# A change to a kernel

A Trainium2 kernel in Tile. Each change is traced through the code before it is run; then its result is given, and at the end why.

## The reference

~~~python
import jax, jax.numpy as jnp
from jax import lax
import numpy as np
D_MODEL = 2048
BATCH = 1
SEQ = 256
DEPTH = 2
CHUNK = 64
N_MIXERS = 2
N_HEADS = 16
HEAD_DIM = D_MODEL // N_HEADS
Q_BLOCK = 128
SGU_CHUNK = 128
SGU_WIDTH = D_MODEL
SGU_GROUPS = 16
SGU_GROUP_DIM = SGU_WIDTH // SGU_GROUPS
D_FF = 4 * D_MODEL
N_FOX = (DEPTH + 1) // 2
N_SGU = DEPTH // 2
EPS = 1e-6
NEG_INF = -1e30
kernel_name = "fox_gmlp_interleaved_hybrid"
def rmsnorm(x, g):
    xf = x.astype(jnp.float32)
    y = xf * lax.rsqrt(jnp.mean(xf * xf, axis=-1, keepdims=True) + EPS)
    return (y * g.astype(jnp.float32)).astype(x.dtype)
def forgetting_attention(h, w_in, b_f, g_q, g_k, w_out):
    B, S, _ = h.shape
    proj = h @ w_in
    q, k, v, f_logit = jnp.split(proj, [D_MODEL, 2 * D_MODEL, 3 * D_MODEL], axis=-1)
    q = q.reshape(B, S, N_HEADS, HEAD_DIM)
    k = k.reshape(B, S, N_HEADS, HEAD_DIM)
    v = v.reshape(B, S, N_HEADS, HEAD_DIM)
    q = rmsnorm(q, g_q).astype(jnp.float32) * (HEAD_DIM ** -0.5)
    k = rmsnorm(k, g_k).astype(jnp.float32)
    log_f = jax.nn.log_sigmoid((f_logit + b_f).astype(jnp.float32))
    c = jnp.cumsum(log_f, axis=1).transpose(0, 2, 1)
    outs = []
    for i in range(S // Q_BLOCK):
        q0 = i * Q_BLOCK
        kend = q0 + Q_BLOCK
        qb = q[:, q0:kend]
        kb = k[:, :kend]
        vb = v[:, :kend]
        s = jnp.einsum('bqhd,bkhd->bhqk', qb, kb)
        s = s + (c[:, :, q0:kend, None] - c[:, :, None, :kend])
        q_pos = q0 + jnp.arange(Q_BLOCK)
        k_pos = jnp.arange(kend)
        mask = k_pos[None, :] <= q_pos[:, None]
        s = jnp.where(mask[None, None], s, NEG_INF)
        p = jax.nn.softmax(s, axis=-1)
        outs.append(jnp.einsum('bhqk,bkhd->bqhd', p.astype(vb.dtype), vb))
    o = jnp.concatenate(outs, axis=1).reshape(B, S, D_MODEL)
    return o @ w_out
def spatial_gating(h, w_in, b_in, g_v, w_s, b_s, w_out):
    B, S, _ = h.shape
    uv = jax.nn.gelu(h @ w_in + b_in)
    u, v = jnp.split(uv, 2, axis=-1)
    n_chunks = S // SGU_CHUNK
    v = v.reshape(B, n_chunks, SGU_CHUNK, SGU_GROUPS, SGU_GROUP_DIM)
    v = rmsnorm(v, g_v)
    tril = jnp.tril(jnp.ones((SGU_CHUNK, SGU_CHUNK), dtype=bool))
    w_causal = jnp.where(tril[None], w_s, jnp.zeros_like(w_s))
    mixed = jnp.einsum('gts,bnsgd->bntgd', w_causal, v)
    mixed = mixed + b_s.T[None, None, :, :, None]
    gated = u * mixed.reshape(B, S, SGU_WIDTH)
    return gated @ w_out
def squared_relu_mlp(h, w1, w2):
    a = jax.nn.relu(h @ w1)
    return (a * a) @ w2
def setup_inputs(seed: int = 0) -> dict:
    key = jax.random.key(seed)
    ks = jax.random.split(key, 20)
    f32 = jnp.float32
    d_in = D_MODEL ** -0.5
    x = jax.random.normal(ks[0], (BATCH, SEQ, D_MODEL), f32)
    g_mix = 1.0 + 0.05 * jax.random.normal(ks[1], (DEPTH, D_MODEL), f32)
    g_mlp = 1.0 + 0.05 * jax.random.normal(ks[2], (DEPTH, D_MODEL), f32)
    fox_w_in = d_in * jax.random.normal(ks[3], (N_FOX, D_MODEL, 3 * D_MODEL + N_HEADS), f32)
    fox_b_f = jnp.linspace(2.0, 6.0, N_HEADS, dtype=f32)[None, :] + 0.1 * jax.random.normal(ks[4], (N_FOX, N_HEADS), f32)
    fox_g_q = 1.0 + 0.05 * jax.random.normal(ks[5], (N_FOX, HEAD_DIM), f32)
    fox_g_k = 1.0 + 0.05 * jax.random.normal(ks[6], (N_FOX, HEAD_DIM), f32)
    fox_w_out = d_in * jax.random.normal(ks[7], (N_FOX, D_MODEL, D_MODEL), f32)
    sgu_w_in = d_in * jax.random.normal(ks[8], (N_SGU, D_MODEL, 2 * SGU_WIDTH), f32)
    sgu_b_in = 0.02 * jax.random.normal(ks[9], (N_SGU, 2 * SGU_WIDTH), f32)
    sgu_g_v = 1.0 + 0.05 * jax.random.normal(ks[10], (N_SGU, SGU_GROUPS, SGU_GROUP_DIM), f32)
    sgu_w_s = 0.5 * SGU_CHUNK ** -0.5 * jax.random.normal(ks[11], (N_SGU, SGU_GROUPS, SGU_CHUNK, SGU_CHUNK), f32)
    sgu_b_s = 1.0 + 0.1 * jax.random.normal(ks[12], (N_SGU, SGU_GROUPS, SGU_CHUNK), f32)
    sgu_w_out = SGU_WIDTH ** -0.5 * jax.random.normal(ks[13], (N_SGU, SGU_WIDTH, D_MODEL), f32)
    mlp_w1 = d_in * jax.random.normal(ks[14], (DEPTH, D_MODEL, D_FF), f32)
    mlp_w2 = 0.5 * D_FF ** -0.5 * jax.random.normal(ks[15], (DEPTH, D_FF, D_MODEL), f32)
    return {"x": x, "g_mix": g_mix, "g_mlp": g_mlp,
            "fox_w_in": fox_w_in, "fox_b_f": fox_b_f, "fox_g_q": fox_g_q, "fox_g_k": fox_g_k, "fox_w_out": fox_w_out,
            "sgu_w_in": sgu_w_in, "sgu_b_in": sgu_b_in, "sgu_g_v": sgu_g_v, "sgu_w_s": sgu_w_s, "sgu_b_s": sgu_b_s, "sgu_w_out": sgu_w_out,
            "mlp_w1": mlp_w1, "mlp_w2": mlp_w2}
def reference(x, g_mix, g_mlp, fox_w_in, fox_b_f, fox_g_q, fox_g_k, fox_w_out,
              sgu_w_in, sgu_b_in, sgu_g_v, sgu_w_s, sgu_b_s, sgu_w_out, mlp_w1, mlp_w2):
    for i in range(DEPTH):
        h = rmsnorm(x, g_mix[i])
        j = i // N_MIXERS
        if i % N_MIXERS == 0:
            x = x + forgetting_attention(h, fox_w_in[j], fox_b_f[j], fox_g_q[j], fox_g_k[j], fox_w_out[j])
        else:
            x = x + spatial_gating(h, sgu_w_in[j], sgu_b_in[j], sgu_g_v[j], sgu_w_s[j], sgu_b_s[j], sgu_w_out[j])
        h = rmsnorm(x, g_mlp[i])
        x = x + squared_relu_mlp(h, mlp_w1[i], mlp_w2[i])
    return x
_drawn_inputs = setup_inputs
def setup_inputs(seed=0):
    import zlib
    import numpy as np
    out = dict(_drawn_inputs(seed))
    spreads = {}
    factors = {'fox_g_q': 3.941, 'fox_g_k': 4.481, 'sgu_b_in': 5.017, 'sgu_g_v': 6.966}
    for name, (base, spread) in spreads.items():
        noise = np.random.default_rng([zlib.crc32(name.encode()), seed]).standard_normal(out[name].shape)
        drawn = base * np.exp(spread * noise) if base else spread * noise
        out[name] = __import__('jax').numpy.asarray(drawn.astype(out[name].dtype))
    for name, factor in factors.items():
        out[name] = (out[name] * factor).astype(out[name].dtype)
    return out
~~~

## The kernel

This version passes the check below. Parts that the changes do not touch are left out, as marked.

~~~python
from contextlib import ExitStack
import concourse.bass as bass
import concourse.tile as tile
from concourse import mybir
from concourse.masks import make_identity
F32 = mybir.dt.float32
F32R = mybir.dt.float32r
AF = mybir.ActivationFunctionType
ALU = mybir.AluOpType
AX = mybir.AxisListType
P = 128
D = 2048
S = 256
NT = S // P
KB = D // P
HEADS = 16
HD = D // HEADS
DFF = 4 * D
NSL = 512
GH = 4
EPS = 1e-6
NEG_INF = -1e30
C_GMIX0, C_GMLP0, C_GMIX1, C_GMLP1 = 0, 16, 32, 48
# ... lines 24 to 52 stand in the diff
            self.nc.scalar.copy(out=hi[:, sl], in_=self.staged[i][:, sl])
    def split_lo(self, i):
        if i >= len(self.halves):
            return
        st, hi = self.staged[i], self.split[i][0]
        lo = self.split[i][1] = self.p_split.tile([P, HALF], F32R, name="w_lo")
        for sl in self.pieces(i):
            self.nc.vector.tensor_tensor(out=lo[:, sl], in0=st[:, sl], in1=hi[:, sl].bitcast(F32), op=ALU.subtract)
    def pieces(self, i):
        n = 2 if i < 2 else 1
        w = HALF // n
        return [slice(j * w, (j + 1) * w) for j in range(n)]
    def at(self, step, fn):
        self.tasks.setdefault(step, []).append(fn)
    def unit_x(self, chunks, opnd, done, by_token=False):
        nc = self.nc
        acc = []
        for c, src in enumerate(chunks):
            for h in range(2):
                i = len(self.halves)
                self.halves.append(src[:, h * HALF:(h + 1) * HALF])
                def work(i=i, k0=c * 4 + h * 2):
                    if not acc:
                        acc.extend(self.acc() for _ in range(NT))
                    hi, lo = self.split[i]
                    o = getattr(self, opnd)
                    order = [(k, t) for k in range(2) for t in range(NT)]
                    if by_token and k0 == KB - 2:
                        order.sort(key=lambda kt: kt[1])
                    for k, t in order:
                        kb = k0 + k
                        ws = slice(k * NSL, (k + 1) * NSL)
                        xh = o[:, kb, 0, t * P:(t + 1) * P]
                        xl = o[:, kb, 1, t * P:(t + 1) * P]
                        nc.tensor.matmul(out=acc[t], lhsT=xh, rhs=hi[:, ws], start=(kb == 0), stop=False)
                        nc.tensor.matmul(out=acc[t], lhsT=xh, rhs=lo[:, ws], start=False, stop=False)
                        nc.tensor.matmul(out=acc[t], lhsT=xl, rhs=hi[:, ws], start=False, stop=(kb == KB - 1))
                self.steps.append(work)
        last = len(self.steps) - 1
        self.at(last, lambda: done(acc, last))
        return last
    def mm_w(self, i, acc, kb, opnd):
        nc = self.nc
        hi, lo = self.split[i]
        o = getattr(self, opnd)
        ws = slice((kb % 8) * P, (kb % 8 + 1) * P)
        nc.tensor.matmul(out=acc, lhsT=hi[:, ws], rhs=o[:, kb, :, :].rearrange("p a s -> p (a s)"),
                         start=(kb == 0), stop=False)
        nc.tensor.matmul(out=acc[:, 0:S], lhsT=lo[:, ws], rhs=o[:, kb, 0, :], start=False, stop=(kb == KB - 1))
    def chunk_w(self, src, opnd, done):
        i = len(self.halves)
        self.halves += [src[:, 0:HALF], src[:, HALF:]]
        acc = []
        for h in range(2):
            def work(h=h):
                if not acc:
                    acc.append(self.acc())
                for kb in range(8 * h, 8 * h + 8):
                    self.mm_w(i + h, acc[0], kb, opnd)
            self.steps.append(work)
# ... lines 113 to 138 stand in the diff
        return self.p_aux.tile([P, NSL], F32, name="aux")
    def rsqrt(self, ss, n, inv, name):
        nc = self.nc
        v = self.small.tile([P, n], F32, name=name + "_v")
        r = self.small.tile([P, n], F32, name=name)
        nc.vector.tensor_scalar(out=v, in0=ss, scalar1=inv, scalar2=EPS, op0=ALU.mult, op1=ALU.add)
# ... lines 145 to 151 stand in the diff
        tot = self.small.tile([P, NT], F32, name="tot_" + key)
        self.nc.vector.tensor_reduce(out=tot, in_=ss, axis=AX.X, op=ALU.add)
        self.r[key] = self.rsqrt(tot, NT, 1.0 / D, "r_" + key)
    def h_init(self, i):
        for k in (2 * i, 2 * i + 1):
            self.put_scaled(self.xT[:, k * S:(k + 1) * S], C_GMIX0, k)
    def put_scaled(self, src, gcol, kb):
        nc = self.nc
        g = self.par[:, gcol + kb:gcol + kb + 1]
        hi, lo = self.H[:, kb, 0, :], self.H[:, kb, 1, :]
        nc.scalar.activation(out=hi, in_=src, func=AF.Copy, scale=g)
        nc.vector.scalar_tensor_tensor(out=lo, in0=src, scalar=g, in1=hi.bitcast(F32), op0=ALU.mult, op1=ALU.subtract)
    def put_parts(self, src, hi, lo):
        nc = self.nc
        nc.scalar.copy(out=hi, in_=src)
        nc.vector.tensor_tensor(out=lo, in0=src, in1=hi.bitcast(F32), op=ALU.subtract)
    def residual(self, n, acc, scale, out=False):
        nc = self.nc
        for t in range(NT):
            w = NSL // 2 if out and n == 3 else NSL
            for a in range(0, NSL, w):
                c0 = n * NSL + a
                xs, part = self.x[:, t, c0:c0 + w], acc[t][:, a:a + w]
                if scale is None:
                    nc.vector.tensor_tensor(out=xs, in0=part, in1=xs, op=ALU.add)
                else:
                    nc.vector.scalar_tensor_tensor(out=xs, in0=part, scalar=scale[:, t:t + 1], in1=xs,
                                                   op0=ALU.mult, op1=ALU.add)
                if out:
                    nc.sync.dma_start(out=self.out[t * P:(t + 1) * P, c0:c0 + w], in_=xs)
    def next_norm(self, n, step, gcol, key):
        nc = self.nc
        if n == 0:
            self.ss[key] = self.small.tile([P, NT, 4], F32, name="ss_" + key)
        for t in range(NT):
            self.square_sum(self.ss[key], t, n)
        def transposes():
            for i in range(2):
                ps = self.aux()
                for j in range(2):
                    f0 = (4 * n + 2 * i + j) * P
                    for t in range(NT):
                        nc.tensor.transpose(out=ps[:, j * S + t * P:j * S + (t + 1) * P],
                                            in_=self.x[:, t, f0:f0 + P], identity=self.ident)
                for j in range(2):
                    self.put_scaled(ps[:, j * S:(j + 1) * S], gcol, 4 * n + 2 * i + j)
            if n == 3:
                self.total_rsqrt(self.ss[key], key)
        return transposes
    def fox(self):
        nc, ins = self.nc, self.ins
        last = {}
        for g in range(4):
            for w in range(3):
                u = g * 3 + w
                src = [ins["fox_in"][u * 4 + c] for c in range(4)]
                done = (lambda acc, step, g=g, w=w: self.fox_qk(g, w, acc, step)) if w < 2 else (
                    lambda acc, step, g=g: self.fox_v(g, acc, step))
# ... lines 210 to 228 left out
    def alloc_a(self):
        self.A = self.p_a.tile([P, KB, 2, S], F32R, name="A")
# ... lines 231 to 241 left out
    def fox_f(self):
# ... lines 243 to 249 left out
        def parts():
# ... lines 251 to 253 left out
        def products():
            ps = self.aux()
# ... lines 256 to 260 left out
        def by_token():
            ps = self.zf = self.aux()
# ... lines 263 to 289 left out
    def fox_c(self):
# ... lines 291 to 293 left out
        ps = self.aux()
# ... lines 295 to 316 left out
    def fox_qk(self, g, w, acc, step):
# ... lines 318 to 333 left out
        def transposes():
            for hp in range(2):
                ps = self.aux()
# ... lines 337 to 355 left out
    def fox_scores(self, g, hp):
# ... lines 357 to 359 left out
        p0, p1 = self.aux(), self.aux()
# ... lines 361 to 374 left out
    def fox_softmax(self, g):
        nc, s = self.nc, self.s
        parts = (slice(0, P), slice(P, P + S))
# ... lines 378 to 392 left out
    def fox_pT(self, g, hp):
# ... lines 394 to 396 left out
        for h in (2 * hp, 2 * hp + 1):
            ps = self.aux()
            for b in range(3):
                nc.tensor.transpose(out=ps[:, b * P:(b + 1) * P], in_=self.s[:, h, b * P:(b + 1) * P],
                                    identity=self.ident)
            nc.scalar.copy(out=self.pT[:, h, :], in_=ps[:, 0:S + P])
    def fox_av(self, g, hp):
        nc = self.nc
        ps = self.aux()
        for j in range(2):
            h = 2 * hp + j
            nc.tensor.matmul(out=ps[:, j * S:(j + 1) * S], lhsT=self.v[:, 0, h * HD:(h + 1) * HD],
                             rhs=self.pT[:, h, 0:S], start=True, stop=False)
            nc.tensor.matmul(out=ps[:, j * S + P:(j + 1) * S], lhsT=self.v[:, 1, h * HD:(h + 1) * HD],
                             rhs=self.pT[:, h, S:S + P], start=False, stop=True)
        kb = g * GH + 2 * hp
        src = ps.rearrange("p (h s) -> p h s", s=S)
        self.put_parts(src, self.A[:, kb:kb + 2, 0, :], self.A[:, kb:kb + 2, 1, :])
    def out_proj(self, name, gcol, key):
        for n in range(4):
            def done(acc, step, n=n):
                self.residual(n, acc, None)
# ... lines 419 to 466 stand in the diff
    def sgu_load(self):
        nc = self.nc
        self.end_mix()
        self.sg = self.mix()
        self.wsT = self.sg.tile([P, 16, P], F32, name="wsT")
        nc.sync.dma_start(out=self.wsT, in_=self.ins["sgu_ws"])
# ... lines 473 to 489 stand in the diff
        bv = self.sg.tile([P, NSL], F32, name="bv")
        bs = self.sg.tile([P, 4, P], F32, name="bs")
        nc.scalar.dma_start(out=bv, in_=self.ins["sgu_bv"][n])
        nc.scalar.dma_start(out=bs, in_=self.ins["sgu_bs"][n])
        v = self.sg.tile([P, NT, 4, HD], F32, name="v_sg")
        sq = self.sg.tile([P, NT, 4, HD], F32, name="v_sq")
        for t in range(NT):
            vt = v[:, t].rearrange("p g d -> p (g d)")
            nc.vector.scalar_tensor_tensor(out=vt, in0=acc[t], scalar=r[:, t:t + 1], in1=bv, op0=ALU.mult,
                                           op1=ALU.add)
            nc.scalar.activation(out=vt, in_=vt, func=AF.Gelu_apprx_tanh)
        ss = self.small.tile([P, NT * 4], F32, name="ss_v")
        v8, sq8 = v.rearrange("p t g d -> p (t g) d"), sq.rearrange("p t g d -> p (t g) d")
        def norm1():
            nc.vector.tensor_tensor(out=sq8, in0=v8, in1=v8, op=ALU.mult)
            nc.vector.tensor_reduce(out=ss, in_=sq8, axis=AX.X, op=ALU.add)
            self.rv = self.rsqrt(ss, NT * 4, 1.0 / HD, "r_v")
        def norm2():
            nc.vector.tensor_tensor(out=sq8, in0=v8, in1=self.rv.unsqueeze(2).broadcast_to([P, NT * 4, HD]),
                                    op=ALU.mult)
        def mix():
            for gp in range(2):
                ps = self.aux()
                for j in range(2):
                    g = 2 * gp + j
                    for t in range(NT):
                        nc.tensor.matmul(out=ps[:, j * S + t * P:j * S + (t + 1) * P], lhsT=sq[:, t, g, :],
                                         rhs=self.wsT[:, 4 * n + g, :], start=True, stop=True)
                for j in range(2):
                    g = 2 * gp + j
                    gv = self.par[:, C_GV + 4 * n + g:C_GV + 4 * n + g + 1]
                    nc.vector.scalar_tensor_tensor(
                        out=self.mixT[:, 4 * n + g, :].rearrange("p (t s) -> p t s", t=NT),
                        in0=ps[:, j * S:(j + 1) * S].rearrange("p (t s) -> p t s", t=NT), scalar=gv,
                        in1=bs[:, g, :].unsqueeze(1).broadcast_to([P, NT, P]), op0=ALU.mult, op1=ALU.add)
        self.at(step + 1, norm1)
        self.at(step + 3, norm2)
# ... lines 527 to 533 stand in the diff
        nc.vector.tensor_tensor(out=a, in0=a, in1=self.rb, op=ALU.mult)
        def gelu():
            nc.scalar.activation(out=a, in_=a, func=AF.Gelu_apprx_tanh, bias=self.par[:, C_BU + kb:C_BU + kb + 1])
        def gate():
            nc.vector.tensor_tensor(out=a, in0=a, in1=self.mixT[:, kb, :], op=ALU.mult)
        def parts():
            self.put_parts(a, self.A[:, kb, 0, :], self.A[:, kb, 1, :])
        self.at(step + 1, gelu)
        self.at(step + 2, gate)
        self.at(step + 3, parts)
    def run(self):
        tc, nc, ins = self.tc, self.nc, self.ins
        with ExitStack() as ctx:
            pool = lambda name, bufs, **kw: ctx.enter_context(tc.tile_pool(name=name, bufs=bufs, **kw))
            const = pool("const", 1)
            self.p_stage = pool("stage", STAGE_BUFS)
            self.p_split = pool("split", SPLIT_BUFS)
            self.small = pool("small", 1)
            self.tmp = pool("tmp", 2)
            dram = pool("dram", 1, space=bass.MemoryType.DRAM)
            self.p_acc = pool("acc", 4, space=bass.MemoryType.PSUM)
            self.p_aux = pool("aux", 4, space=bass.MemoryType.PSUM)
            self.p_a = pool("a", 1)
            mix = ctx.enter_context(ExitStack())
            self.mix = lambda: mix.enter_context(tc.tile_pool(name="mix", bufs=1))
            self.end_mix = mix.close
            self.att = self.mix()
            self.ss, self.r = {}, {}
            self.H = const.tile([P, KB, 2, S], F32R, name="H")
            self.x = const.tile([P, NT, D], F32, name="x_res")
            self.par = const.tile([P, N_PAR], F32, name="par")
            self.c_dram = dram.tile([HEADS, S], F32, name="c_dram")
            self.ident = const.tile([P, P], F32, name="ident")
            self.tri = const.tile([P, P], F32, name="tri")
# ... lines 568 to 573 stand in the diff
            self.sgu()
            self.mlp(1, "mlp1", None, None)
            with tc.manual_schedule():
                nc.gpsimd.dma_start(out=self.par, in_=ins["par"])
                xT = self.xT = self.p_a.tile([P, 2 * KB * S], F32, name="A")
# ... lines 579 to 585 stand in the diff
                warm = self.aux()
                for i in range(4):
                    nc.tensor.matmul(out=warm[:, 0:2 * P], lhsT=self.UO[:, 0:P], rhs=self.UO, start=True, stop=True)
                make_identity(nc, self.ident)
                nc.gpsimd.memset(self.tri, 0.0)
                nc.gpsimd.affine_select(out=self.tri, in_=self.tri, compare_op=ALU.is_ge, fill=NEG_INF, base=0,
# ... lines 592 to 598 stand in the diff
                    self.split_hi(i)
                    self.split_lo(i)
                nc.vector.tensor_scalar(out=self.gq, in0=self.par[:, C_GQ:C_GQ + 1], scalar1=float(HD) ** -0.5,
                                        scalar2=None, op0=ALU.mult)
                self.split_hi(SPLIT_AHEAD)
# ... lines 604 to 614 stand in the diff
                        fn()
                    i += 1
def _x_chunks(w):
    n = w.shape[1] // NSL
    v = w.reshape(4, 4, P, n, NSL).transpose(3, 0, 2, 1, 4)
    return v.reshape(n * 4, P, 4 * NSL)
# ... lines 621 to 626 stand in the diff
    wi = i["fox_w_in"][0]
    qkv = wi[:, :3 * D].reshape(D, 3, 4, NSL).transpose(0, 2, 1, 3).reshape(D, 3 * D)
    sw, sb = i["sgu_w_in"][0], i["sgu_b_in"][0]
    par = [cols(i["g_mix"][0]), cols(i["g_mlp"][0]), cols(i["g_mix"][1]), cols(i["g_mlp"][1]),
           cols(i["fox_g_q"][0]), cols(i["fox_g_k"][0]), cols(i["sgu_g_v"][0]), cols(sb[:D]),
           np.broadcast_to(i["fox_b_f"][0], (P, HEADS))]
    x = i["x"][0]
    a = {
        "x": x.reshape(NT, P, D).transpose(1, 0, 2).reshape(P, NT * D),
        "xT": x.T.reshape(KB, P, S).transpose(1, 0, 2).reshape(P, KB * S),
        "par": np.concatenate(par, axis=1),
        "fox_in": _x_chunks(qkv),
# ... lines 639 to 645 stand in the diff
        "sgu_ws": i["sgu_w_s"][0].transpose(2, 0, 1),
        "sgu_bv": np.broadcast_to(sb[D:].reshape(4, 1, NSL), (4, P, NSL)),
        "sgu_bs": np.broadcast_to(i["sgu_b_s"][0].reshape(4, 1, 4, P), (4, P, 4, P)),
    }
    return {k: np.ascontiguousarray(v) for k, v in a.items()}
def kernel(**inputs):
    import numpy as np
    import concourse.bacc as bacc
    from concourse.bass_utils import run_bass_kernel_spmd
    laid = _lay_out({k: np.asarray(v) for k, v in inputs.items()})
    nc = bacc.Bacc("TRN2", target_bir_lowering=False, num_devices=1)
    arrays, ins = {}, {}
    for name, a in laid.items():
        arrays[f"in_{name}"] = a
        ins[name] = nc.dram_tensor(f"in_{name}", a.shape, mybir.dt.from_np(a.dtype), kind="ExternalInput").ap()
    out = nc.dram_tensor("out_0", (S, D), F32, kind="ExternalOutput").ap()
    with tile.TileContext(nc) as tc:
        Build(tc, ins, out).run()
    r = run_bass_kernel_spmd(nc, [arrays], core_ids=[0])
    return r.results[0]["out_0"].reshape(1, S, D)
~~~

## The check

Each version is built for the chip and then run in the instruction-level simulator with its race detector on. The run must end, and the outputs must be finite and agree with the reference within bounds. A version can fail by a data race, a semaphore race, a deadlock, NaN or inf, wrong values, a read of memory that it has not written, or a refusal by the build. The simulator fills memory that was never written with NaN and refuses most reads of bytes that still belong to an earlier tile. Tile gives a tile its slot at its first write; tiles of one tag take their slots in the order in which the code first writes them, while other ready work may be reordered; a deadlock over slots is found when the kernel is built.

## Change 1, to the kernel above

~~~diff
--- before.py
+++ after.py
@@ -24,29 +24,39 @@
 C_GQ, C_GK, C_GV, C_BU, C_BF = 64, 65, 66, 82, 98
 N_PAR = 114
 HALF = 1024
-STAGE_BUFS = 6
-SPLIT_BUFS = 6
+STAGE_BUFS = 4
+SPLIT_BUFS = 4
 SPLIT_AHEAD = 3
 LOAD_AHEAD = SPLIT_AHEAD + STAGE_BUFS - 1
+MC = 8
+UNITS = (2, 2, 2, 2, 2, 2, 2, 1)
+DMA_SUMS = True
 class Build:
     def __init__(self, tc, ins, out):
         self.tc, self.nc, self.ins, self.out = tc, tc.nc, ins, out
         self.halves = []
         self.steps = []
+        self.sums = {}
+        self.quads = {}
         self.tasks = {}
         self.split = {}
         self.staged = {}
     def load(self, i):
-        if i >= len(self.halves) or i in self.staged:
+        if i >= len(self.halves) or i in self.staged or callable(self.halves[i]):
             return
         st = self.p_stage.tile([P, HALF], F32, name="w_stage")
         self.staged[i] = st
         src = self.halves[i]
         for sl in self.pieces(i):
             self.nc.sync.dma_start(out=st[:, sl], in_=src[:, sl])
+    def sum_up(self, i):
+        for fn in self.sums.get(i, ()):
+            fn()
     def split_hi(self, i):
         if i >= len(self.halves):
             return
+        if callable(self.halves[i]):
+            self.staged[i] = self.halves[i]()
         hi = self.p_split.tile([P, HALF], F32R, name="w_hi", bufs=SPLIT_BUFS + 1)
         self.split[i] = [hi, None]
         for sl in self.pieces(i):
@@ -113,26 +123,6 @@
         last = len(self.steps) - 1
         self.at(last, lambda: done(acc[0], last))
         return last
-    def pair_w(self, srcs, opnd, dones):
-        i = len(self.halves)
-        for src in srcs:
-            self.halves += [src[:, 0:HALF], src[:, HALF:]]
-        acc = []
-        def run(parts):
-            def work():
-                if not acc:
-                    acc.extend(self.acc() for _ in range(2))
-                for c, a, b in parts:
-                    for kb in range(a, b):
-                        self.mm_w(i + 2 * c + kb // 8, acc[c], kb, opnd)
-            self.steps.append(work)
-        run([(0, 0, 8)])
-        run([(0, 8, 12), (1, 0, 4)])
-        run([(1, 4, 12)])
-        run([(0, 12, 16), (1, 12, 16)])
-        last = len(self.steps) - 1
-        for c in range(2):
-            self.at(last, lambda c=c: dones[c](acc[c], last))
     def acc(self):
         return self.p_acc.tile([P, NSL], F32, name="acc")
     def aux(self):
@@ -145,7 +135,7 @@
         nc.gpsimd.tensor_tensor(out=r, in0=v, in1=self.mhalf[:, 0:n], op=ALU.pow)
         return r
     def square_sum(self, ss, t, n):
-        junk = self.tmp.tile([P, NSL], F32, name="junk", bufs=1)
+        junk = self.tmp.tile([P, 2, S], F32, name="m_a").rearrange("p a s -> p (a s)")
         self.nc.scalar.activation(out=junk, in_=self.x[:, t, n * NSL:(n + 1) * NSL], func=AF.Square,
                                   accum_out=ss[:, t, n:n + 1])
     def total_rsqrt(self, ss, key):
@@ -419,48 +409,253 @@
                 tr = self.next_norm(n, step, gcol, key)
                 self.at(step + (2 if n < 3 else 1), tr)
             self.unit_x([self.ins[name][n * 4 + c] for c in range(4)], "A", done)
+    def pair_w3(self, srcs, done, late=False):
+        nc = self.nc
+        i = len(self.halves)
+        acc = []
+        index = {}
+        def run(parts, new):
+            for c, h in new:
+                index[c, h] = len(self.halves)
+                self.halves.append(srcs[c][:, h * HALF:(h + 1) * HALF])
+            def work():
+                if not acc:
+                    if late:
+                        acc.extend(self.acc()[:, 0:S] for _ in range(2))
+                    else:
+                        bank = self.acc()
+                        acc.extend((bank[:, 0:S], bank[:, S:2 * S], bank))
+                for c, a, b in parts:
+                    for kb in range(a, b):
+                        hi, lo = self.split[index[c, kb // 8]]
+                        ws = slice((kb % 8) * P, (kb % 8 + 1) * P)
+                        xh, xl = self.H[:, kb, 0, :], self.H[:, kb, 1, :]
+                        nc.tensor.matmul(out=acc[c], lhsT=hi[:, ws], rhs=xh, start=(kb == 0), stop=False)
+                        nc.tensor.matmul(out=acc[c], lhsT=hi[:, ws], rhs=xl, start=False, stop=False)
+                        nc.tensor.matmul(out=acc[c], lhsT=lo[:, ws], rhs=xh, start=False, stop=(kb == KB - 1))
+            self.steps.append(work)
+        if late:
+            run([(0, 0, 8)], [(0, 0)])
+            yield
+            run([(0, 8, 12), (1, 0, 4)], [(0, 1)])
+            yield
+            run([(1, 4, 12)], [(1, 0)])
+            yield
+            run([(0, 12, 16), (1, 12, 16)], [(1, 1)])
+        else:
+            for c in range(2):
+                for h in range(2):
+                    run([(c, 8 * h, 8 * h + 8)], [(c, h)])
+                    if (c, h) != (1, 1):
+                        yield
+        self.at(len(self.steps) - 1, lambda: done(acc))
+        yield
+    def relu2(self, c, p):
+        nc = self.nc
+        rb2 = self.rb.unsqueeze(1).broadcast_to([P, 2, S])
+        def done(acc):
+            a = self.tmp.tile([P, 2, S], F32, name="m_a")
+            if len(acc) == 3:
+                nc.vector.scalar_tensor_tensor(out=a, in0=acc[2].rearrange("p (b s) -> p b s", s=S), scalar=0.0, in1=rb2,
+                                               op0=ALU.max, op1=ALU.mult)
+            else:
+                for j in range(2):
+                    nc.vector.scalar_tensor_tensor(out=a[:, j, :], in0=acc[j], scalar=0.0, in1=self.rb,
+                                                   op0=ALU.max, op1=ALU.mult)
+            nc.scalar.activation(out=a, in_=a, func=AF.Square)
+            o = self.A[:, 8 * (c % 2) + 2 * p:8 * (c % 2) + 2 * p + 2, :, :]
+            self.put_parts(a, o[:, :, 0, :], o[:, :, 1, :])
+            if self.by_sums(c, 0) or self.by_sums(c, 1):
+                self.quarter_sums(c, p, a)
+        return done
+    def quarter_sums(self, c, p, a):
+        nc = self.nc
+        s = self.sp.tile([P, 4, P], F32, name="sums")
+        a11, a21, a12, a22 = a[:, 0, 0:P], a[:, 0, P:S], a[:, 1, 0:P], a[:, 1, P:S]
+        nc.vector.tensor_tensor(out=s[:, 0], in0=a22, in1=a21, op=ALU.subtract)
+        nc.vector.scalar_tensor_tensor(out=s[:, 1], in0=s[:, 0], scalar=-1.0, in1=a11, op0=ALU.mult, op1=ALU.subtract)
+        nc.vector.tensor_tensor(out=s[:, 2], in0=a11, in1=a21, op=ALU.subtract)
+        nc.vector.tensor_tensor(out=s[:, 3], in0=a12, in1=s[:, 1], op=ALU.add)
+        o = self.SC[:, c % 2, p, :, :, :]
+        self.put_parts(s, o[:, :, 0, :], o[:, :, 1, :])
+    def token_r(self, key):
+        nc = self.nc
+        r = self.r[key]
+        dg = self.tmp.tile([P, 2, S], F32, name="m_a")[:, 0, :]
+        for t in range(NT):
+            nc.vector.tensor_scalar(out=dg[:, t * P:(t + 1) * P], in0=self.ident, scalar1=r[:, t:t + 1], scalar2=None,
+                                    op0=ALU.mult)
+        ps = self.aux()
+        nc.tensor.matmul(out=ps[:, 0:S], lhsT=self.UO[:, P:2 * P], rhs=dg, start=True, stop=True)
+        nc.scalar.copy(out=self.rb, in_=ps[:, 0:S])
+    def add_x(self, t, n, bank, op=ALU.add, out=False):
+        for a in range(0, NSL, NSL // 2 if out == 2 else NSL):
+            w = NSL // 2 if out == 2 else NSL
+            xs = self.x[:, t, n * NSL + a:n * NSL + a + w]
+            self.nc.vector.tensor_tensor(out=xs, in0=xs, in1=bank[:, a:a + w], op=op)
+            if out:
+                self.nc.sync.dma_start(out=self.out[t * P:(t + 1) * P, n * NSL + a:n * NSL + a + w], in_=xs)
+    def w2_quad(self, l, c, n, q):
+        return self.ins["w2"][((l * MC + c) * 4 + n) * 2 + q]
+    def sum_unit(self, l, c, u, out):
+        nc = self.nc
+        n0, n1 = 2 * u, 2 * u + 1
+        bank, quad = {}, {}
+        first, last = {}, {}
+        def blk(q, t):
+            def get(k):
+                b = 8 * (c % 2) + 2 * k + q
+                return self.A[:, b, 0, t * P:(t + 1) * P], self.A[:, b, 1, t * P:(t + 1) * P]
+            return get
+        def summed(n):
+            return lambda k: (self.SC[:, c % 2, k, n, 0, :], self.SC[:, c % 2, k, n, 1, :])
+        plan = (("p1", "Q", 0, "b11", blk(0, 0), ((0, n0, ALU.add),)),
+                ("p3", "C12", 0, "b22", summed(3), ((0, n1, ALU.add),)),
+                ("p2", "C11", 0, "b21", blk(1, 0), ((0, n0, ALU.add),)),
+                ("p6", "Q", 1, "b22", summed(1), ((1, n0, ALU.add),)),
+                ("p7", "R", 0, "b11", summed(2), ((1, n1, ALU.subtract),)),
+                ("p5", "Q", 2, "b12", summed(0), ((0, n1, ALU.subtract), (1, n1, ALU.subtract))),
+                ("p4", "R", 1, "b21", blk(1, 1), ((1, n0, ALU.add),)))
+        ends = ((0, n0, "C11"), (0, n1, "Q"), (1, n0, "R"), (1, n1, "Q"))
+        for name, bname, before, b, x, adds in plan:
+            for j in range(2):
+                i = len(self.halves)
+                self.halves.append(lambda b=b, j=j: quad[b][:, j * HALF:(j + 1) * HALF])
+                def work(i=i, j=j, bname=bname, before=before, x=x):
+                    if bname not in bank:
+                        bank[bname] = self.aux() if bname in "QR" else self.acc()
+                    hi, lo = self.split[i]
+                    for k in range(2):
+                        xh, xl = x(2 * j + k)
+                        ws = slice(k * NSL, (k + 1) * NSL)
+                        for m, (s, w) in enumerate(((xh, hi), (xh, lo), (xl, hi))):
+                            nc.tensor.matmul(out=bank[bname], lhsT=s, rhs=w[:, ws], start=(before == j == k == m == 0),
+                                             stop=(j == k == 1 and m == 2), skip_group_check=True)
+                self.steps.append(work)
+                step = len(self.steps) - 1
+                first.setdefault(name, step)
+                last[name] = step
+                if j == 1:
+                    for t, n, op in adds:
+                        self.at(step + 1, lambda t=t, n=n, op=op, bname=bname: self.add_x(
+                            t, n, bank[bname], op, out and (t, n, bname) in ends))
+                yield
+        def load(b, n, q):
+            t = quad[b] = self.sp.tile([P, 2 * HALF], F32, name=b)
+            nc.sync.dma_start(out=t, in_=self.w2_quad(l, c, n, q))
+            if b == "b12" and DMA_SUMS:
+                nc.gpsimd.dma_start(out=t, in_=self.w2_quad(l, c, n0, 0), accum_op=ALU.add)
+        ahead = dict(b11=9, b22=9, b21=9, b12=13)
+        for b, n, q, use, free in (("b11", n0, 0, "p1", "p7"), ("b22", n1, 1, "p3", "p6"), ("b21", n0, 1, "p2", "p4"),
+                                   ("b12", n1, 0, "p2", "p5")):
+            step = max(first[use] - SPLIT_AHEAD - ahead[b], self.free.get(b, 0), 0)
+            self.quads.setdefault(step, []).append(lambda b=b, n=n, q=q: load(b, n, q))
+            self.free[b] = last[free] - SPLIT_AHEAD + 1
+        def sums(o, x, y, op):
+            return lambda: nc.vector.tensor_tensor(out=quad[o], in0=quad[x], in1=quad[y], op=op)
+        def dma_sum(o, x):
+            return lambda: nc.gpsimd.dma_start(out=quad[o], in_=quad[x], accum_op=ALU.add)
+        t2 = first["p6"] - 1
+        if not DMA_SUMS:
+            self.sums.setdefault(t2 - 2, []).append(sums("b12", "b12", "b11", ALU.add))
+        self.sums.setdefault(t2, []).append(sums("b22", "b22", "b12", ALU.add))
+        self.sums.setdefault(first["p7"] - 1, []).append(sums("b11", "b22", "b11", ALU.subtract))
+        if DMA_SUMS:
+            self.sums.setdefault(t2 + 1, []).append(dma_sum("b21", "b22"))
+        else:
+            self.sums.setdefault(first["p7"] + 1, []).append(sums("b21", "b21", "b22", ALU.add))
+        assert t2 > last["p3"] and t2 + 1 > last["p2"] and first["p7"] - 1 > last["p1"]
+    def plain_unit(self, l, c, u, out, ended):
+        nc = self.nc
+        for n in (2 * u, 2 * u + 1):
+            acc = []
+            for q in range(2):
+                for h in range(2):
+                    i = len(self.halves)
+                    self.halves.append(self.w2_quad(l, c, n, q)[:, h * HALF:(h + 1) * HALF])
+                    def work(i=i, q=q, h=h, acc=acc, n=n):
+                        if not acc:
+                            acc.extend(self.acc() for _ in range(NT))
+                        hi, lo = self.split[i]
+                        order = [(k, t) for k in range(2) for t in range(NT)]
+                        if out and n == 3 and q == h == 1:
+                            order.sort(key=lambda kt: kt[1])
+                        for k, t in order:
+                            b = 8 * (c % 2) + 2 * (2 * h + k) + q
+                            xh, xl = (self.A[:, b, a, t * P:(t + 1) * P] for a in range(2))
+                            ws = slice(k * NSL, (k + 1) * NSL)
+                            for m, (s, w) in enumerate(((xh, hi), (xh, lo), (xl, hi))):
+                                nc.tensor.matmul(out=acc[t], lhsT=s, rhs=w[:, ws], start=(q == h == k == m == 0),
+                                                 stop=(q == h == k == 1 and m == 2))
+                    self.steps.append(work)
+                    if (q, h) == (1, 1):
+                        step = len(self.steps) - 1
+                        def done(acc=acc, n=n, step=step):
+                            for t in range(NT):
+                                self.add_x(t, n, acc[t], out=out and (2 if n == 3 else 1))
+                            if ended:
+                                ended(n, step)
+                        self.at(step, done)
+                    yield
+    def by_sums(self, c, u):
+        return UNITS[c] > u
+    def second(self, l, c, out, ended):
+        for u in range(2):
+            if self.by_sums(c, u):
+                yield from self.sum_unit(l, c, u, out)
+            else:
+                yield from self.plain_unit(l, c, u, out, ended)
+    def first(self, l, c):
+        for p in range(4):
+            b = (l * MC + c) * 8 + 2 * p
+            yield from self.pair_w3([self.ins["w1"][b], self.ins["w1"][b + 1]], self.relu2(c, p), late=c == p == 0)
+    @staticmethod
+    def merge(a, na, b, nb):
+        i = j = 0
+        while i < na or j < nb:
+            if j >= nb or (i < na and i * nb <= j * na):
+                next(a)
+                i += 1
+            else:
+                next(b)
+                j += 1
+        for g in (a, b):
+            assert next(g, None) is None
     def mlp(self, l, key, gcol, nkey):
-        nc, ins = self.nc, self.ins
-        w1, w2 = ins["w1"], ins["w2"]
-        def relu2(kb):
-            def done(acc, step):
-                part = self.tmp.tile([P, S], F32, name="m_part")
-                a = self.tmp.tile([P, S], F32, name="m_a")
-                nc.scalar.copy(out=part, in_=acc[:, S:2 * S])
-                nc.vector.tensor_tensor(out=a, in0=acc[:, 0:S], in1=part, op=ALU.add)
-                nc.vector.scalar_tensor_tensor(out=a, in0=a, scalar=0.0, in1=a, op0=ALU.max, op1=ALU.mult)
-                self.put_parts(a, self.A[:, kb, 0, :], self.A[:, kb, 1, :])
-            return done
-        def square_r():
-            r = self.r[key]
-            r2 = self.small.tile([P, NT], F32, name="r2_" + key)
-            nc.vector.tensor_tensor(out=r2, in0=r, in1=r, op=ALU.mult)
-            self.r2 = r2
-        for c in range(4):
-            src = [w1[(l * 4 + c) * 16 + j] for j in range(16)]
-            j = 0
-            if c == 0:
-                self.pair_w(src[0:2], "H", [relu2(0), relu2(1)])
-                self.at(len(self.steps) + 2, square_r)
-                j = 2
-            for kb in range(j, 16):
-                self.chunk_w(src[kb], "H", relu2(kb))
-            for n in range(4):
-                def done(acc, step, n=n, c=c):
-                    self.residual(n, acc, self.r2, out=c == 3 and nkey is None)
-                    if c < 3 or nkey is None:
-                        return
-                    self.at(step + 2, self.next_norm(n, step, gcol, nkey))
-                u = ((l * 4 + c) * 4 + n) * 4
-                self.unit_x([w2[u + i] for i in range(4)], "A", done, by_token=nkey is None and c == 3 and n == 3)
+        s0 = len(self.steps)
+        self.free = dict.fromkeys(("b11", "b12", "b21", "b22"), s0 + 1)
+        def begin():
+            self.end_mix()
+            self.sp = self.mix()
+            self.SC = self.sp.tile([P, 2, 4, 4, 2, P], F32R, name="SC")
+        self.at(s0, begin)
+        self.at(s0 + 2, lambda: self.token_r(key))
+        def ended(n, step):
+            self.at(step + 2, self.next_norm(n, step, gcol, nkey))
+        for _ in self.first(l, 0):
+            pass
+        for c in range(MC):
+            n2 = sum(14 if self.by_sums(c, u) else 8 for u in range(2))
+            end = c == MC - 1
+            g2 = self.second(l, c, end and nkey is None, ended if end and nkey is not None else None)
+            if c < MC - 1:
+                self.merge(self.first(l, c + 1), 16, g2, n2)
+                continue
+            for j in range(n2):
+                next(g2)
+            assert next(g2, None) is None
+            e = len(self.steps) - 1
+            if self.by_sums(c, 0) and nkey is not None:
+                for n in range(2):
+                    self.at(e - 5 + n, lambda n=n, e=e: self.at(e - 3 + n, self.next_norm(n, 0, gcol, nkey)))
     def sgu(self):
         nc, ins = self.nc, self.ins
         s0 = len(self.steps)
-        self.at(s0 - 20, self.sgu_load)
+        self.at(s0 - 11, self.sgu_load)
         for n in range(4):
             self.unit_x([ins["sgu_v"][n * 4 + c] for c in range(4)], "H",
                         lambda acc, step, n=n: self.sgu_v(n, acc, step))
-        self.at(s0 + 14, self.sgu_rb)
+        self.at(s0 + 14, lambda: self.token_r("mix1"))
         for kb in range(16):
             self.chunk_w(ins["sgu_u"][kb], "H", lambda acc, step, kb=kb: self.sgu_u(kb, acc, step))
         self.out_proj("sgu_out", C_GMLP1, "mlp1")
@@ -473,17 +668,6 @@
         self.mixT = self.sg.tile([P, 16, S], F32, name="mixT")
         nc.vector.tensor_tensor(out=self.wsT, in0=self.wsT,
                                 in1=self.UO[:, 0:P].unsqueeze(1).broadcast_to([P, 16, P]), op=ALU.mult)
-    def sgu_rb(self):
-        nc = self.nc
-        r = self.r["mix1"]
-        dg = self.tmp.tile([P, S], F32, name="diag_r", bufs=1)
-        for t in range(NT):
-            nc.vector.tensor_scalar(out=dg[:, t * P:(t + 1) * P], in0=self.ident, scalar1=r[:, t:t + 1], scalar2=None,
-                                    op0=ALU.mult)
-        ps = self.aux()
-        nc.tensor.matmul(out=ps[:, 0:S], lhsT=self.UO[:, P:2 * P], rhs=dg, start=True, stop=True)
-        self.rb = self.sg.tile([P, S], F32, name="rb")
-        nc.scalar.copy(out=self.rb, in_=ps[:, 0:S])
     def sgu_v(self, n, acc, step):
         nc = self.nc
         r = self.r["mix1"]
@@ -527,7 +711,7 @@
         self.at(step + 5, mix)
     def sgu_u(self, kb, acc, step):
         nc = self.nc
-        part = self.tmp.tile([P, S], F32, name="m_part")
+        part = self.tmp.tile([P, 2, S], F32, name="m_a")[:, 0, :]
         a = self.sg.tile([P, S], F32, name="u_a", bufs=3)
         nc.scalar.copy(out=part, in_=acc[:, S:2 * S])
         nc.vector.tensor_tensor(out=a, in0=acc[:, 0:S], in1=part, op=ALU.add)
@@ -568,6 +752,7 @@
             self.UO = const.tile([P, 2 * P], F32, name="UO")
             self.mhalf = const.tile([P, 8], F32, name="mhalf")
             self.gq = const.tile([P, 1], F32, name="gq")
+            self.rb = const.tile([P, S], F32, name="rb")
             self.fox()
             self.out_proj("fox_out", C_GMLP0, "mlp0")
             self.mlp(0, "mlp0", C_GMIX1, "mix1")
@@ -579,7 +764,8 @@
                 for i in range(KB // 2):
                     sl = slice(2 * i * S, 2 * (i + 1) * S)
                     nc.sync.dma_start(out=xT[:, sl], in_=ins["xT"][:, sl])
-                    self.load(i)
+                    if i < STAGE_BUFS:
+                        self.load(i)
                 nc.gpsimd.memset(self.UO, 1.0)
                 nc.gpsimd.memset(self.mhalf, -0.5)
                 nc.scalar.copy(out=self.gq, in_=self.mhalf[:, 0:1])
@@ -592,7 +778,7 @@
                                         pattern=[[-1, P]], channel_multiplier=1)
                 nc.gpsimd.affine_select(out=self.UO[:, 0:P], in_=self.UO[:, 0:P], compare_op=ALU.is_ge, fill=0.0,
                                         base=0, pattern=[[1, P]], channel_multiplier=-1)
-                for i in range(KB // 2, LOAD_AHEAD):
+                for i in range(STAGE_BUFS, LOAD_AHEAD):
                     self.load(i)
                 for i in range(SPLIT_AHEAD):
                     self.h_init(i)
@@ -604,11 +790,14 @@
                 i = 0
                 while i < len(self.steps) or any(s >= i for s in self.tasks):
                     self.now = i
+                    for fn in self.quads.get(i, ()):
+                        fn()
                     self.load(i + LOAD_AHEAD)
                     if i + SPLIT_AHEAD < KB // 2:
                         self.h_init(i + SPLIT_AHEAD)
+                    self.split_lo(i + SPLIT_AHEAD)
+                    self.sum_up(i + SPLIT_AHEAD + 1)
                     self.split_hi(i + SPLIT_AHEAD + 1)
-                    self.split_lo(i + SPLIT_AHEAD)
                     if i < len(self.steps):
                         self.steps[i]()
                     for fn in self.tasks.get(i, ()):
@@ -621,6 +810,10 @@
 def _w_chunks(w):
     n = w.shape[1] // P
     return w.reshape(KB, P, n, P).transpose(2, 1, 0, 3).reshape(n, P, KB * P)
+def _quads(w):
+    v = w.reshape(MC, 4, 2, P, 4, NSL).transpose(0, 4, 2, 3, 1, 5)
+    import numpy as np
+    return np.reshape(v, (MC * 8, P, 4 * NSL))
 def _lay_out(i):
     import numpy as np
     cols = lambda a: np.reshape(a, (-1, P)).T
@@ -639,7 +832,7 @@
         "fox_f": wi[:, 3 * D:].reshape(KB, P, HEADS).transpose(1, 0, 2).reshape(P, KB * HEADS),
         "fox_out": _x_chunks(i["fox_w_out"][0]),
         "w1": np.concatenate([_w_chunks(w) for w in i["mlp_w1"]]),
-        "w2": np.concatenate([_x_chunks(w) for l in i["mlp_w2"] for w in l.reshape(4, D, D)]),
+        "w2": np.concatenate([_quads(w) for w in i["mlp_w2"]]),
         "sgu_v": _x_chunks(sw[:, D:]),
         "sgu_u": _w_chunks(sw[:, :D]),
         "sgu_out": _x_chunks(i["sgu_w_out"][0]),
~~~

### Trace

1. The diff in order.
- Constants: `STAGE_BUFS` and `SPLIT_BUFS` 6→4, so `w_stage` has 4 slots, `w_hi` 5, `w_lo` 4, and `LOAD_AHEAD` is 6.
- `load`, `split_hi`, `sum_up`: halves may be callables that return slices of quads.
- `pair_w` becomes `pair_w3` (acc banks); `junk`, `dg` and `part` share tag `m_a`.
- `relu2`, `quarter_sums`: write `A` and `SC`.
- `sum_unit`: seven products, banks Q and R in aux, C11 and C12 in acc; quads `b11`..`b22`, two accumulating DMAs.
- `plain_unit`, `first`, `merge`, `mlp`: a new schedule.
- `sgu_load` moves to `s0 - 11`; `rb` moves to const.
- Main loop: `split_lo` now precedes `sum_up` and `split_hi`; w2 is laid out by `_quads`.

2. Is the algebra right? The sums are s0=a22−a21, s1=a21−a22−a11, s2=a11−a21, s3=a12+s1. The weights become b12'=b12+b11, b22'=b22+b12+b11, b11'=b22'−b11=b22+b12, b21'=b21+b22'.
C[0,n0]=p1+p2=a11b11+a12b21.
C[1,n0]=(p1+p6)+(p7+p4): the b11 coefficient is a11+s1+a22=a21, b12 and b22 give s1+s2+a22=0, and b21 gives a22.
C[0,n1]=p3−(p1+p6+p5): b11 gives 0, b12 gives a11, b22 gives s3−s1=a12.
C[1,n1]=−p7−(p1+p6+p5): b12 gives −s2+a11=a21, b22 gives −s2−s1=a22. All four match.

3. Layout. `_quads` yields index (c,n,q) with columns (k,NSL), from row block 2k+q. `w2_quad` indexes `((l * MC + c) * 4 + n) * 2 + q`. `relu2` puts pair p in A blocks 8(c%2)+2p and +1, and `blk` reads 8(c%2)+2k+q. w1 index (l·8+c)·8+2p spans 64 chunks per layer. `s` is [P,4,P], as is `o[:, :, 0, :]`. Consistent.

4. PSUM bits. In the shared bank of `pair_w3`, group c=0 reaches kb 15 before c=1 starts, so the second start clears only bits of a finished group; the Trainium skill's PSUM page says bits, not data, are cleared. The late form interleaves groups, but in two banks. In Q only p1 has start (`before == j == k == m == 0`); p6 and p5 accumulate, and the VectorE reads between them leave the bits alone. R is started by p7 and continued by p4.

5. Bank slots. Q lives from p1 until the add after p5, R from p7 until the add after p4; with the next Q, at most two long-lived aux banks overlap, leaving two for transposes. In acc: C11, C12 and a pair bank, plus one being drained; four suffice. The add of p1 is traced at last[p1]+1, before p6 (p3 and p2 lie between), so no accumulation is traced ahead of its read. The same holds for p6→p5 and p7→p4, each with two steps between.

6. Quad updates against splits. Could a sum overwrite a quad before its low part is taken? At iteration i the order is `split_lo(i+3)`, `sum_up(i+4)`, `split_hi(i+4)`. For t2=first[p6]−1, last[p3]≤t2−1 has been split fully; b21's sum at t2+1 follows the low split of index t2≥last[p2]. The assert states these bounds, and p6's first high split comes one iteration after the b22 sum. Closed by the reordered loop.

7. Quad reload. `self.free[b] = last[free] - SPLIT_AHEAD + 1`: the last low split is at iteration last−3, the reload at last−2. The b11 subtraction reading b22 runs at first[p7]−5; merging 16 with 28 steps puts at most about one other step between, so this is ≤ last[p6]−3. For the next unit, b21 may reload at last[p4]−2 and is split no sooner than last[p4]+1. Writers precede readers under each name.

8. Accumulating DMAs are issued from gpsimd, which the Trainium skill's DMA page requires for accumulation. Such a DMA reads its destination and writes later, so other writes must be ordered by semaphore. Both target quad tiles, F32, 2048 elements a row; the plain load and the accumulate write the same tile, a write-after-write that Tile tracks, as are the b22 sum before `dma_sum` and the split after it.

9. Late pair: is there a slot cycle? Half s0+1 is read at steps s0+1 and s0+3; half s0+2 is last read at s0+2. At iteration s0+2, `lo(s0+5)` finds s0+1..s0+4 in use. If it had to wait for s0+1, VectorE would stall until PE step s0+3, which follows `token_r`'s matmul, which needs `dg` behind that same `lo`: a cycle.

10. The allocator takes slots from a free pool. Half s0+2 is freed after step s0+2, which is ahead of `token_r` on PE and needs only halves s0+2 and s0+3, already split. `lo(s0+5)` takes that slot, then `dg` follows. `lo(s0+6)` waits for step s0+3, traced after `dg`. `hi(s0+6)` likewise takes the slot of s0+2. Closed on that allocation rule, though without slack.

11. Stage: at iteration i, tiles i+3..i+6 are live, four; i+2's low part was taken an iteration before. In the prologue, loads 4 and 5 wait on splits that other queues issue. No cycle.

12. `rb`: r["mlp0"] arrives at task s0, `token_r` at s0+2, the first `relu2` at s0+3. For sgu, r["mix1"] is set at s0+1, `rb` at s0+14, first used after s0+32.

13. Closing `sp`: with e=s0−1 the closing task is at e−10. p5 occupies e−11 and e−10, and a step precedes its tasks, so the last SC read is traced. p4 reads A and splits whose low part was made by e−11. Just in time.

14. The norm of n=0 and 1 runs at e−5 and e−4, after the final add at e−7; `ss` is created at e−5. H is no longer read by layer 0, and kb 12 is read at step s0+6, after the transposes at s0+1.

15. Space. After: const 52716, A 32768, stage 16384, split 36864, m_a 4096, sp 32768+32768+2048=67584: 210412 bytes. Before, in the sgu phase: const 51692, A 32768, stage 24576, split 53248, the four old tmp tags 7168, sg 40960: also 210412. The limit is about 212,800; small loses `r2` and gains nothing, so what fitted still fits.

16. No fault was found. The riskiest new access is `lo(s0+5)` during the late pair, closed by half s0+2 being free after step s0+2; next is the accumulate into b21, closed by `split_lo` running before `sum_up`. Hidden fox lines remain unseen. The forecast is a pass.

Verdict before the run: it passes the check (chance of passing: 77 in 100).

### Result

The version passed the check.

## Why change 1 passed

A near version produced NaN or inf:

~~~text
output 0 (1, 256, 2048): relative error nan (under 2e-2 is asked for); farthest at (0, 0, 0): nan for -0.5664291381835938; 262144 of 524288 elements are not finite
~~~

From that version to this one (the hunks that bear on the fault; 3 others are left out):

~~~diff
--- before.py
+++ after.py
@@ -498,5 +498,5 @@
     def w2_quad(self, l, c, n, q):
         return self.ins["w2"][((l * MC + c) * 4 + n) * 2 + q]
-    def sum_unit(self, l, c, u):
+    def sum_unit(self, l, c, u, out):
         nc = self.nc
         n0, n1 = 2 * u, 2 * u + 1
@@ -517,4 +517,5 @@
                 ("p5", "Q", 2, "b12", summed(0), ((0, n1, ALU.subtract), (1, n1, ALU.subtract))),
                 ("p4", "R", 1, "b21", blk(1, 1), ((1, n0, ALU.add),)))
+        ends = ((0, n0, "C11"), (0, n1, "Q"), (1, n0, "R"), (1, n1, "Q"))
         for name, bname, before, b, x, adds in plan:
             for j in range(2):
@@ -537,5 +538,6 @@
                 if j == 1:
                     for t, n, op in adds:
-                        self.at(step + 1, lambda t=t, n=n, op=op, bname=bname: self.add_x(t, n, bank[bname], op))
+                        self.at(step + 1, lambda t=t, n=n, op=op, bname=bname: self.add_x(
+                            t, n, bank[bname], op, out and (t, n, bname) in ends))
                 yield
         def load(b, n, q):
@@ -592,15 +594,16 @@
                             for t in range(NT):
                                 self.add_x(t, n, acc[t], out=out and (2 if n == 3 else 1))
-                            self.ended(n, step)
+                            if ended:
+                                ended(n, step)
                         self.at(step, done)
                     yield
     def by_sums(self, c, u):
         return UNITS[c] > u
-    def second(self, l, c, out):
+    def second(self, l, c, out, ended):
         for u in range(2):
             if self.by_sums(c, u):
-                yield from self.sum_unit(l, c, u)
+                yield from self.sum_unit(l, c, u, out)
             else:
-                yield from self.plain_unit(l, c, u, out)
+                yield from self.plain_unit(l, c, u, out, ended)
     def first(self, l, c):
         for p in range(4):
~~~

The easiest place to break is the last chunk of the second layer. There `UNITS` ends in 1, so `by_sums(7, 0)` is true: columns 0 to 1023 finish in `sum_unit` and only columns 1024 to 2047 in `plain_unit`. Only `add_x` with a true `out` issues the store. This version passes `out` into `sum_unit` and stores when `(t, n, bname) in ends`.

The four entries pick each block's last add: C11 (p2) for (0,n0), Q (p5) for (0,n1) and (1,n1), R (p4) for (1,n0). The other adds to those blocks, p1, p3, p6 and p7, carry a different bank name, so nothing is stored early.

The near version called `self.add_x(t, n, bank[bname], op)`, so `out` stayed False. Half the output was never stored: 256 × 1024 = 262144, exactly the message's count, with NaN at (0, 0, 0), inside those columns. The deciding rule comes from the check's description: memory never written holds NaN. The other differing lines shown change only how `ended` is handed over, which does not decide whether columns 0 to 1023 are stored; the three hunks left out are not printed.

The trace in hindsight. The forecast was right. 

The recount of the algebra (2), quad order (6, 7) and bytes (210412 in 15) agrees. Steps 2 and 6 carry most of the verdict. The gap: no step follows the store to `self.out`, and `ends` is never quoted, so the break that struck the near version went untested. Step 16 names `lo(s0+5)` as the riskiest access instead.

Step 10 rested on slots coming from a free pool; the build found no deadlock, which settles that doubt here. The race-detected run also settles the ordering doubt of step 8 in the simulator; the chip was not run.

To carry over. When a change splits the final accumulation into several code paths, list every output block, find its last add, and check that this add issues the store on each path, including the last, uneven chunk.
